# A change to a kernel

A Trainium2 kernel in Tile. Each change is traced through the code before it is run; then its result is given, and at the end why.

## The inputs

From the reference program:

~~~python
D_MODEL = 1024
BATCH = 1
SEQ = 1024
DEPTH = 2
DEC_BATCH = 8
DEC_SEQ = 4
PAST_LEN = 8192
PAGE_SIZE = 128
N_EVEN = (DEPTH + 1) // 2
N_ODD = DEPTH // 2
A_WIDTH = D_MODEL // 2
A_GROUP = 16
A_GROUPS = A_WIDTH // A_GROUP
A_STATE = 64
S5_MIN_STEP = 1e-3
S5_MAX_STEP = 1e-1
B_WIDTH = D_MODEL // 2
B_EXPAND = 128
B_HEADS = B_WIDTH // B_EXPAND
B_KDIM = B_EXPAND
B_VDIM = B_WIDTH // B_HEADS
B_CHUNK = 16
EVEN_SPLITS = tuple(int(s) for s in np.cumsum([A_WIDTH, A_WIDTH, B_WIDTH, B_WIDTH, B_WIDTH]))
EVEN_IN = 2 * A_WIDTH + 4 * B_WIDTH
C_HEAD = 64
C_HEADS = D_MODEL // C_HEAD
C_DECAY_LORA = max(32, int(round(1.8 * D_MODEL ** 0.5 / 32)) * 32)
C_AAA_LORA = max(32, int(round(1.8 * D_MODEL ** 0.5 / 32)) * 32)
C_MV_LORA = max(32, int(round(1.3 * D_MODEL ** 0.5 / 32)) * 32)
C_GATE_LORA = max(32, int(round(0.6 * D_MODEL ** 0.8 / 32)) * 32)
C_VRES_LAYERS = max(N_ODD - 1, 0)
DECAY_SCALE = math.exp(-0.5)
RMS_EPS = 1e-6
GN_EPS = 64e-5
~~~

The reference program's inputs, by name, type and shape:

~~~text
x_prompt: float32 [1, 1024, 1024]
x_sample: float32 [8, 4, 1024]
state_ssm_re: float32 [1, 8, 32, 64]
state_ssm_im: float32 [1, 8, 32, 64]
state_hgrn: float32 [1, 8, 4, 128, 128]
state_wkv: float32 [1, 8, 16, 64, 64]
state_shift: float32 [1, 8, 1024]
norm_w: float32 [2, 1024]
final_norm_w: float32 [1024]
even_w_in: float32 [1, 1024, 3072]
even_w_out: float32 [1, 1024, 1024]
ssm_lambda_re: float32 [1, 32, 64]
ssm_lambda_im: float32 [1, 32, 64]
ssm_log_step: float32 [1, 32]
ssm_b_re: float32 [1, 32, 64, 16]
ssm_b_im: float32 [1, 32, 64, 16]
ssm_c_re: float32 [1, 32, 16, 64]
ssm_c_im: float32 [1, 32, 16, 64]
ssm_d: float32 [1, 32, 16]
ssm_glu_w: float32 [1, 512, 512]
ssm_glu_b: float32 [1, 512]
hgrn_lower_bounds: float32 [1, 512]
hgrn_norm_w: float32 [1, 128]
rw_mix: float32 [1, 6, 1024]
rw_w_rkvz: float32 [1, 4, 1024, 1024]
rw_w0: float32 [1, 1024]
rw_w1: float32 [1, 1024, 64]
rw_w2: float32 [1, 64, 1024]
rw_a0: float32 [1, 1024]
rw_a1: float32 [1, 1024, 64]
rw_a2: float32 [1, 64, 1024]
rw_v0: float32 [0, 1024]
rw_v1: float32 [0, 1024, 32]
rw_v2: float32 [0, 32, 1024]
rw_g1: float32 [1, 1024, 160]
rw_g2: float32 [1, 160, 1024]
rw_k_k: float32 [1, 1024]
rw_k_a: float32 [1, 1024]
rw_r_k: float32 [1, 16, 64]
rw_ln_w: float32 [1, 1024]
rw_ln_b: float32 [1, 1024]
rw_w_o: float32 [1, 1024, 1024]
~~~

## The kernel

This version passes the check below. Parts that the changes do not touch are left out, as marked.

~~~python
import math
from contextlib import ExitStack, contextmanager
import concourse.bass as bass
import concourse.tile as tile
from concourse import mybir
from concourse.masks import make_identity
F32 = mybir.dt.float32
F32R = mybir.dt.float32r
U32 = mybir.dt.uint32
I32 = mybir.dt.int32
AF = mybir.ActivationFunctionType
ALU = mybir.AluOpType
PSUM = bass.MemoryType.PSUM
D = 1024
SEQ = 1024
NB, NS = 8, 4
NT = SEQ + NB * NS
KT = D // 128
CH = 352
NCH = 3
# ... lines 21 to 23 left out
class Builder:
    def __init__(self, tc, I, O, dbg=None):
        self.tc, self.nc, self.I, self.O = tc, tc.nc, I, O
# ... lines 27 to 35 left out
    def dma(self, out, in_):
        self.nc.sync.dma_start(out, in_)
    def evac(self, out, in_, cols, bias_to=None):
        ca, cd = 110 + 0.83 * cols, 80 + 1.04 * cols
        if bias_to == "act" or (bias_to is None and self.load["act"] + ca <= self.load["dve"] + cd):
            self.load["act"] += ca
            return self.nc.scalar.activation(out, in_, AF.Copy)
        self.load["dve"] += cd
        return self.nc.vector.tensor_copy(out, in_)
# ... lines 45 to 69 left out
    def constants(self):
        nc, cp = self.nc, self.cp
        self.ident = cp.tile([128, 128], F32, name="ident")
# ... lines 73 to 92 left out
        ps = self.pp.tile([128, 128], F32, tag="x", name="bc", bufs=6)
# ... lines 94 to 96 left out
        nc, I = self.nc, self.I
# ... lines 98 to 128 left out
    def proj_in(self, xh, xl, order):
        nc = self.nc
        W = self.I["even_w_in"][0]
# ... lines 132 to 157 left out
    def s5_params(self, keep, sp):
        nc, I = self.nc, self.I
        T = lambda name, *sh: sp.tile([128, *sh], F32, name=name)
# ... lines 161 to 174 left out
        V, G = nc.vector, nc.gpsimd
        V.tensor_scalar(out=lr, in0=lr, scalar1=-1e-4, scalar2=None, op0=ALU.min)
        ls = T("ls", 32)
        self.dma(ls[:1], I["ssm_log_step"])
        ps = self.pp.tile([128, 32], F32, tag="x", name="lps", bufs=6)
# ... lines 180 to 203 left out
        V.tensor_tensor(out=lrs, in0=lr, in1=step, op=ALU.mult)
        V.tensor_tensor(out=ang, in0=li, in1=step, op=ALU.mult)
# ... lines 206 to 208 left out
        V.tensor_scalar(out=lrs, in0=lrs, scalar1=8.0, scalar2=None, op0=ALU.mult)
        exp(self.mag8, lrs)
        rounded(rn, ang, 1.0 / (2 * math.pi))
        c1, c2 = 6.28125, 0.0019350051879882812
        minus_multiples(r, rn, ang, (c1, c2, 2 * math.pi - c1 - c2))
        V.tensor_scalar(out=r, in0=r, scalar1=3.1415925, scalar2=-3.1415925, op0=ALU.min, op1=ALU.max)
        sn, hs, cs = T("sn", 32), T("hs", 32), T("cs", 32)
        nc.scalar.activation(sn, r, AF.Sin)
        nc.scalar.activation(hs, r, AF.Sin, scale=0.5)
        V.tensor_tensor(out=cs, in0=hs, in1=hs, op=ALU.mult)
        V.tensor_scalar(out=cs, in0=cs, scalar1=-2.0, scalar2=1.0, op0=ALU.mult, op1=ALU.add)
# ... lines 220 to 233 left out
        V.tensor_tensor(out=pr[:, :, 1], in0=mag, in1=cs, op=ALU.mult)
        V.tensor_tensor(out=pi[:, :, 1], in0=mag, in1=sn, op=ALU.mult)
# ... lines 236 to 242 left out
        V.tensor_tensor(out=den, in0=lr, in1=lr, op=ALU.mult)
        V.tensor_tensor(out=nr, in0=li, in1=li, op=ALU.mult)
        V.tensor_tensor(out=den, in0=den, in1=nr, op=ALU.add)
        V.reciprocal(out=den, in_=den)
        V.tensor_scalar(out=nr, in0=pr[:, :, 1], scalar1=1.0, scalar2=None, op0=ALU.subtract)
        nli = T("nli", 32)
        V.tensor_scalar(out=nli, in0=li, scalar1=-1.0, scalar2=None, op0=ALU.mult)
        cmul(V, cr, ci, (nr, pi[:, :, 1]), (lr, nli))
        V.tensor_tensor(out=cr, in0=cr, in1=den, op=ALU.mult)
        V.tensor_tensor(out=ci, in0=ci, in1=den, op=ALU.mult)
# ... lines 253 to 259 left out
        V.tensor_scalar(out=self.xi, in0=self.xi, scalar1=sgn, scalar2=-1.0, op0=ALU.mult, op1=ALU.mult)
        self.gr, self.gi = K("gr", 32, 9), K("gi", 32, 9)
        V.tensor_scalar(out=self.gr, in0=pr, scalar1=sgn, scalar2=None, op0=ALU.mult)
        V.tensor_scalar(out=self.gi, in0=pi, scalar1=-1.0, scalar2=None, op0=ALU.mult)
        self.a4r, self.a4i = K("a4r", 32), K("a4i", 32)
        V.tensor_copy(self.a4r, pr[:, :, 4])
        V.tensor_scalar(out=self.a4i, in0=pi[:, :, 4], scalar1=sgn, scalar2=-1.0, op0=ALU.mult, op1=ALU.mult)
        V.tensor_scalar(out=sn, in0=sn, scalar1=sgn, scalar2=None, op0=ALU.mult)
# ... lines 268 to 300 left out
        for t, (x, y) in ((self.h0, ("re", "im")), (self.h0s, ("im", "re"))):
            for q in range(2):
                st = sp.tile([128, 128], F32, tag="st", name="st", bufs=2)
# ... lines 304 to 311 left out
    def s5_quarter(self, sp, m):
        nc, I = self.nc, self.I
        V, G = nc.vector, nc.gpsimd
        g0 = 8 * m
        gs = slice(g0, g0 + 8)
        T = lambda name, *sh, bufs=1, dt=F32: sp.tile([128, *sh], dt, tag=name, name=name, bufs=bufs)
# ... lines 318 to 354 left out
        V.tensor_tensor(out=dd[:16], in0=self.ident[:16, :16].unsqueeze(1).broadcast_to([16, 8, 16]),
                        in1=self.dT[:16, gs].unsqueeze(2).broadcast_to([16, 8, 16]), op=ALU.mult)
        V.tensor_tensor(out=KK[:16, :, 0:16], in0=KK[:16, :, 0:16], in1=dd[:16], op=ALU.add)
# ... lines 358 to 384 left out
        f2 = lambda t: t[:].rearrange("p g c -> p (g c)")
        G.tensor_tensor(out=r1, in0=r1, in1=r2, op=ALU.add)
        Ht = T("Ht", 8, 128)
        V.tensor_tensor_scan(out=f2(Ht), data0=f2(dec), data1=f2(r1), initial=0.0, op0=ALU.mult, op1=ALU.add)
        m1, m2, ms = T("r1", 8, 128), T("r2", 8, 128), T("tb", 8, 128)
        G.tensor_tensor(out=m2, in0=Ht, in1=sinn, op=ALU.mult)
        V.tensor_tensor(out=m1, in0=Ht, in1=cosn, op=ALU.mult)
# ... lines 392 to 396 left out
        V.tensor_tensor(out=HP[:, :, 1:128], in0=m1[:, :, 0:127], in1=ms[:, :, 0:127], op=ALU.add)
        V.tensor_tensor(out=self.fin[:, gs].unsqueeze(2), in0=m1[:, :, 127:128], in1=ms[:, :, 127:128], op=ALU.add)
        sf, sg = self.sfin[:, :, gs], T("sg", NB, 8)
        bc = lambda t: t[:, gs].unsqueeze(1).broadcast_to([128, NB, 8])
        V.tensor_tensor(out=sf, in0=self.h0[:, :, gs], in1=bc(self.a4r), op=ALU.mult)
        V.tensor_tensor(out=sg, in0=self.h0s[:, :, gs], in1=bc(self.a4i), op=ALU.mult)
        V.tensor_tensor(out=sf, in0=sf, in1=sg, op=ALU.add)
        V.tensor_tensor(out=sf, in0=sf, in1=sinc[:].rearrange("p g b -> p b g"), op=ALU.add)
# ... lines 405 to 415 left out
    def s5_finish(self, sp):
        nc, O = self.nc, self.O
        ps = self.pp.tile([128, 128], F32, tag="x", name="fps", bufs=6)
        nc.tensor.transpose(ps[:32], self.fin, self.ident)
        ft = sp.tile([128, 128], F32, tag="st", name="st", bufs=2)
# ... lines 421 to 426 left out
            ft = sp.tile([128, 128], F32, tag="st", name="st", bufs=2)
# ... lines 428 to 431 left out
        nc, G, V = self.nc, self.nc.gpsimd, self.nc.vector
        K = lambda name, *sh, dt=F32: kp.tile([128, *sh], dt, name=name)
        f = K("cauf", 128)
        G.affine_select(out=f, in_=self.ones, pattern=[[1, 128]], compare_op=ALU.is_ge, fill=0.0, base=0,
                        channel_multiplier=-1)
# ... lines 437 to 439 left out
        G.affine_select(out=self.bm[:32], in_=self.ones[:32, :NB], pattern=[[-NS, NB]], compare_op=ALU.is_ge, fill=0.0,
                        base=0, channel_multiplier=1)
        G.affine_select(out=self.bm[:32], in_=self.bm[:32], pattern=[[NS, NB]], compare_op=ALU.is_ge, fill=0.0,
                        base=NS - 1, channel_multiplier=-1)
        g = K("cbf", 32)
        V.tensor_tensor(out=g[:32].rearrange("p (b t) -> p b t", t=NS),
                        in0=f[:32, 0:32].rearrange("p (b t) -> p b t", t=NS),
                        in1=self.bm[:32].unsqueeze(2).broadcast_to([32, NB, NS]), op=ALU.mult)
# ... lines 448 to 459 left out
    def hgrn_head(self, sp, h):
        nc, I, O, pp = self.nc, self.I, self.O, self.pp
        V, G, A = nc.vector, nc.gpsimd, nc.scalar
        T = lambda name, *sh, bufs=1, dt=F32: sp.tile([128, *sh], dt, tag=name, name=name, bufs=bufs)
        PS = lambda *sh: pp.tile([128, *sh], F32, tag="x", name="hp", bufs=6)
# ... lines 465 to 467 left out
        S0 = T("hS0", NB, 128)
# ... lines 469 to 471 left out
        A.activation(lf, lf, AF.Exp, scale=-1.0)
        A.activation(lf, lf, AF.Ln, bias=self.one)
        V.scalar_tensor_tensor(out=lf, in0=f, scalar=0.0, in1=lf, op0=ALU.min, op1=ALU.subtract)
        b = T("hb", NT)
        V.tensor_tensor_scan(out=b, data0=self.rs, data1=lf, initial=0.0, op0=ALU.mult, op1=ALU.add)
        G.tensor_tensor(out=f, in0=lf, in1=f, op=ALU.subtract)
# ... lines 478 to 491 left out
        V.tensor_tensor(out=dl, in0=b3[:, :, 127:128], in1=b3[:, :, 111:112], op=ALU.subtract)
        V.tensor_copy(wq[:, 0], r4[:, 0])
        V.tensor_tensor(out=wq[:, 1:8], in0=r4[:, 1:8], in1=dl[:, 0:7].broadcast_to([128, 7, 4]), op=ALU.add)
# ... lines 495 to 498 left out
        V.tensor_tensor(out=v33(b), in0=v33(b), in1=rr[:].unsqueeze(2).broadcast_to([128, 33, 32]), op=ALU.subtract)
# ... lines 500 to 528 left out
        for c in range(2):
# ... lines 530 to 537 left out
            for i in range(4):
                m, cs = 32 * (i + 1), slice(32 * i, 32 * i + 32)
# ... lines 540 to 545 left out
        St = None
        for c in range(2):
            po = PS(4, 128)
            for j in range(4):
# ... lines 550 to 555 left out
                Sn = T("hS", 128, bufs=2)
# ... lines 557 to 560 left out
                St = Sn
# ... lines 562 to 567 left out
        for s in range(NB):
            cs = slice(SEQ + NS * s, SEQ + NS * s + NS)
# ... lines 570 to 584 left out
        for c in range(NCH):
            cs = slice(CH * c, CH * c + CH)
# ... lines 587 to 623 left out
    def proj_out(self, sp, W, src, res, out_d, name):
# ... lines 625 to 631 left out
        for m in range(KT):
# ... lines 633 to 635 left out
            self.dense(w, xh, xl, lambda ps, c0, n: V.tensor_tensor(
                out=r[:, c0:c0 + n], in0=r[:, c0:c0 + n], in1=ps, op=ALU.add))
            self.dma(out_d[m], r)
            self.dump(name, r, m)
    def col_rstd(self, sp, acc, rbc):
        nc = self.nc
        ss = sp.tile([128, 9], F32, tag="ss", name="ss", bufs=1)
        for i in range(9):
            n = 128 if i < 8 else 32
            c0 = 128 * i
            ps = self.pp.tile([128, 1], F32, tag="x", name="nps", bufs=6)
# ... lines 647 to 650 left out
    def norm1(self, kp, sp):
        nc, V, G, A = self.nc, self.nc.vector, self.nc.gpsimd, self.nc.scalar
        acc = sp.tile([128, NT], F32, name="acc")
        hs = []
        for k in range(KT):
            h = sp.tile([128, NT], F32, tag="h1t", name="h1t", bufs=8)
            self.dma(h, self.h1_d[k])
            hs.append(h)
            sq = sp.tile([128, NT], F32, tag="sq", name="sq", bufs=2)
            A.activation(sq, h, AF.Square)
            if k == 0:
                V.tensor_copy(acc, sq)
            else:
                V.tensor_tensor(out=acc, in0=acc, in1=sq, op=ALU.add)
# ... lines 665 to 668 left out
        for k in range(KT):
            x = kp.tile([128, NT], F32, tag="xn1", name="xn1", bufs=8)
            V.scalar_tensor_tensor(out=x, in0=hs[k], scalar=self.nw1[:, k:k + 1], in1=rbc, op0=ALU.mult, op1=ALU.mult)
            self.xn.append(x)
            self.dump("xn1", x, k)
            G.tensor_copy(last[:, k, 0:1], x[:, SEQ - 1:SEQ])
            G.tensor_copy(last[:, k, 1:9].unsqueeze(2), x[:, SEQ:NT].rearrange("p (b t) -> p b t", t=NS)[:, :, NS - 1:NS])
        lo = sp.tile([128, KT, 128], F32, name="lo")
        for q in range(2):
            ps = self.pp.tile([128, 4, 128], F32, tag="x", name="lps", bufs=6)
            for j in range(4):
                nc.tensor.transpose(ps[:9, j], last[:, 4 * q + j], self.ident)
            self.evac(lo[:9, 4 * q:4 * q + 4], ps[:9], 512)
        lf = lo[:].rearrange("p k f -> p (k f)")
        self.dma(self.O["p_shift"][0], lf[0:1])
        self.dma(self.O["s_shift"][0], lf[1:9])
        sl = sp.tile([128, D], F32, name="sl")
        self.dma(sl[:8], self.I["state_shift"][0])
        self.sh = kp.tile([128, KT, NB], F32, name="sh")
        ps = self.pp.tile([128, KT, NB], F32, tag="x", name="sps", bufs=6)
        for k in range(KT):
            nc.tensor.transpose(ps[:, k], sl[:8, 128 * k:128 * k + 128], self.ident[:8, :8])
        self.evac(self.sh, ps, KT * NB)
    def shifted(self, sp, k):
        V, G = self.nc.vector, self.nc.gpsimd
# ... lines 694 to 698 left out
        G.tensor_tensor(out=fst(d), in0=self.sh[:, k].unsqueeze(2), in1=fst(x), op=ALU.subtract)
        return d
    def mixed(self, sp, m):
        xs = []
        for k in range(KT):
            d = self.shifted(sp, k)
            x = d
            self.nc.vector.scalar_tensor_tensor(out=x, in0=d, scalar=self.mix[:, m * KT + k:m * KT + k + 1],
                                                in1=self.xn[k], op0=ALU.mult, op1=ALU.add)
            xs.append(x)
            yield x
    def split_mixed(self, sp, m):
        xh, xl = [], []
        for k, x in enumerate(self.mixed(sp, m)):
# ... lines 713 to 715 left out
            xh.append(a)
            xl.append(b)
        return xh, xl
    def proj1(self, sp):
        nc, I, V, G, A, tc = self.nc, self.I, self.nc.vector, self.nc.gpsimd, self.nc.scalar, self.tc
        def evt(name="ev"):
            return self.ev.tile([128, NT], F32, tag="ev", name=name, bufs=3)
        def cut(t, n=128):
# ... lines 724 to 727 left out
        def second(parts):
# ... lines 729 to 731 left out
            for src, r0, j in parts:
                rs = slice(r0, r0 + src.shape[0])
# ... lines 734 to 739 left out
        def product(ps, w, x, c0, first, last):
            (wh, wl), (xh, xl) = w, x
            cs = slice(c0, c0 + CH)
            nc.tensor.matmul(ps, wh, xh[:, cs], start=first, stop=False)
            nc.tensor.matmul(ps, wh, xl[:, cs], start=False, stop=False)
            nc.tensor.matmul(ps, wl, xh[:, cs], start=False, stop=last)
        hp = tc.high_priority
        lo = evt("lora")
        for nm, m, r0 in (("w", 1, 0), ("a", 4, 64)):
# ... lines 749 to 751 left out
            self.dense(w, xh, xl, (lambda ps, c0, n: A.activation(lo[0:64, c0:c0 + n], ps[:64], AF.Tanh)) if nm == "w" else
                       (lambda ps, c0, n: A.activation(lo[64:128, c0:c0 + n], ps[:64], AF.Copy)), m=64)
        wa = cut(lo)
        for m in range(KT):
            ms = slice(128 * m, 128 * m + 128)
            wh, wl = second([(I["rw_w2"][0, :, ms], 0, 0), (I["rw_a2"][0, :, ms], 64, 0)])
            for r0, bias, dst, name in ((0, self.w0, self.sw_d, "sw"), (64, self.a0, self.a_d, "aa")):
                rs, ev = slice(r0, r0 + 64), evt()
                for c in range(NCH):
                    ps = self.pp.tile([128, CH], F32, tag="d", name="dps", bufs=2)
                    product(ps, (wh[rs, 0], wl[rs, 0]), (wa[0][rs], wa[1][rs]), c * CH, True, True)
                    A.activation(ev[:, c * CH:c * CH + CH], ps, AF.Sigmoid, bias=bias[:, m:m + 1])
                self.dma(dst[m], ev)
                self.dump(name, ev, m)
        for j, m, dst, name in ((1, 2, self.k_d, "k"), (0, 0, self.r_d, "r"), (2, 3, self.v_d, "v"), (3, 5, self.z_d, "z")):
            with hp():
                xh, xl = self.split_mixed(sp, m)
            for t in range(KT):
# ... lines 770 to 772 left out
                self.dense(w, xh, xl, (lambda ps, c0, n: A.activation(ev[:, c0:c0 + n], ps, AF.Silu)) if name == "z" else
                           (lambda ps, c0, n: self.evac(ev[:, c0:c0 + n], ps, n)))
                self.dma(dst[t], ev)
                self.dump(name, ev, t)
                if name == "r":
                    self.rwkv_pre(self.prep, t)
        gs = []
        for c0, n in ((0, 128), (128, 32)):
# ... lines 781 to 783 left out
            self.dense(w, xh, xl, lambda ps, q0, q: A.activation(t[:n, q0:q0 + q], ps[:n], AF.Sigmoid), m=n)
            gs.append(cut(t, n))
        for m in range(KT):
            ms = slice(128 * m, 128 * m + 128)
# ... lines 788 to 790 left out
            for c in range(NCH):
                cs = slice(c * CH, c * CH + CH)
                ps = self.pp.tile([128, CH], F32, tag="d", name="dps", bufs=2)
                product(ps, (wh[:, 0], wl[:, 0]), gs[0], c * CH, True, False)
                product(ps, (wh[:32, 1], wl[:32, 1]), [x[:32] for x in gs[1]], c * CH, False, True)
                V.tensor_tensor(out=ev[:, cs], in0=ev[:, cs], in1=ps, op=ALU.mult)
            self.dma(self.g_d[m], ev)
            self.dump("g", ev, m)
    def rwkv_constants(self, kp):
        nc, G, V, I = self.nc, self.nc.gpsimd, self.nc.vector, self.I
        K = lambda name, *sh, dt=F32: kp.tile([128, *sh], dt, name=name)
# ... lines 802 to 810 left out
        V.tensor_scalar(out=self.omka, in0=vec["k_a"], scalar1=-1.0, scalar2=1.0, op0=ALU.mult, op1=ALU.add)
        self.rwv = vec
# ... lines 813 to 817 left out
        self.cm = K("cm", 2, 64)
        for r in (0, 64):
            for j in range(2):
                G.affine_select(out=self.cm[r:r + 64, j], in_=self.ones[r:r + 64, 0:64], pattern=[[1, 64]],
# ... lines 822 to 824 left out
        for r in (0, 32, 64, 96):
# ... lines 826 to 829 left out
            for j in range(2):
# ... lines 831 to 833 left out
                V.tensor_tensor(out=o.rearrange("p (b t) -> p b t", t=NS), in0=o.rearrange("p (b t) -> p b t", t=NS),
                                in1=self.bm2[r:r + 32].unsqueeze(2).broadcast_to([32, NB, NS]), op=ALU.mult)
# ... lines 836 to 842 left out
        self.SM = [K(f"SM{i}", 5, 32) for i in range(KT)]
        self.PC = [K(f"PC{i}", 24) for i in range(KT)]
    def rwkv_pre(self, sp, p):
        nc, I, O, pp = self.nc, self.I, self.O, self.pp
        V, G, A = nc.vector, nc.gpsimd, nc.scalar
        T = lambda name, *sh, bufs=1, dt=F32: sp.tile([128, *sh], dt, tag=name, name=name, bufs=bufs)
        PS = lambda *sh: pp.tile([128, *sh], F32, tag="x", name="pre", bufs=6)
        c1 = lambda t: t[:, p:p + 1]
        W = self.rwv
        SM, PC = self.SM[p], self.PC[p]
        for hf in range(2):
            c0, n = (0, 512) if hf == 0 else (512, 544)
            gs = slice(c0, c0 + n)
# ... lines 856 to 858 left out
            ZR, BK = T("ZR", 8, 2, 64, bufs=2), T("BK", 8, 2, 64, bufs=2)
            t1, t2, t3, t4 = (T(f"e{i}", 544)[:, :n] for i in range(4))
            A.activation(t1, k, AF.Copy, scale=c1(W["k_k"]))
            A.activation(t2, t1, AF.Square)
            for c in range(0, n, n // 2):
                cs = slice(c, c + n // 2)
                ps = PS(n // 2)
                nc.tensor.matmul(ps, self.blk, t2[:, cs], start=True, stop=True)
                V.tensor_scalar(out=t2[:, cs], in0=ps, scalar1=1e-24, scalar2=None, op0=ALU.max)
            A.activation(t2, t2, AF.Ln, scale=4294967296.0)
            A.activation(t2, t2, AF.Exp, scale=-0.5, bias=self.lnb)
            V.tensor_tensor(out=t1, in0=t1, in1=t2, op=ALU.mult)
            V.tensor_tensor_scan(out=t3, data0=self.rs1[:, gs], data1=sw, initial=0.0, op0=ALU.mult, op1=ALU.add)
            G.tensor_tensor(out=t4, in0=t3, in1=sw, op=ALU.subtract)
            P = sw
            A.activation(P, t3, AF.Exp, scale=-CDEC)
            A.activation(t3, t3, AF.Exp, scale=CDEC)
            A.activation(t4, t4, AF.Exp, scale=-CDEC)
            pr = lambda t: t[:, 0:512].rearrange("p (n c) -> p n c", c=64)
            G.tensor_copy(PC[:, 8 * hf:8 * hf + 8].unsqueeze(2), pr(P)[:, :, 63:64])
            if hf:
                G.tensor_copy(PC[:, 16:24].unsqueeze(2), P[:, 512:544].rearrange("p (b t) -> p b t", t=NS)[:, :, NS - 1:NS])
            def both(e, x, y, main, j):
                e.tensor_tensor(out=main, in0=pr(x), in1=pr(y), op=ALU.mult)
                if hf:
                    e.tensor_tensor(out=SM[:, j], in0=x[:, 512:544], in1=y[:, 512:544], op=ALU.mult)
            both(V, t1, t4, ZR[:, :, 0], 0)
            G.tensor_tensor(out=t1, in0=t1, in1=a, op=ALU.mult)
            both(V, t1, t3, BK[:, :, 0], 3)
            A.activation(a, a, AF.Identity, scale=c1(W["k_a"]), bias=c1(self.omka))
            V.tensor_tensor(out=k, in0=k, in1=a, op=ALU.mult)
            both(V, k, t3, BK[:, :, 1], 4)
            both(V, r, P, ZR[:, :, 1], 1)
            V.scalar_tensor_tensor(out=r, in0=r, scalar=c1(W["r_k"]), in1=k, op0=ALU.mult, op1=ALU.mult)
            self.dma(self.rk_d[p][:, gs], r)
            self.dma(self.zr_d[p][:, 8 * hf:8 * hf + 8], ZR)
            self.dma(self.bk_d[p][:, 8 * hf:8 * hf + 8], BK)
            ps = PS(8, 64)
            for c in range(8):
                for h in range(2):
                    hr = slice(64 * h, 64 * h + 64)
                    nc.tensor.matmul(ps[hr, c], BK[hr, c, 0], ZR[hr, c, 0], start=True, stop=True)
            Nt = T("Nt", 8, 64, bufs=2)
            V.tensor_tensor(out=Nt, in0=ps, in1=self.cm[:, 0].unsqueeze(1).broadcast_to([128, 8, 64]), op=ALU.mult)
            self.dma(self.n_d[p][:, 8 * hf:8 * hf + 8], Nt)
        N, X, tm = T("sN", 32, 32), T("sX", 32, 32), T("sT", 272)
        for hf in range(2):
            for h in range(2):
                q, o = 32 * hf + 16 * h, 32 * hf
                self.dma(N[q:q + 16], self.n_d[p][64 * h + o:64 * h + o + 32, :, o:o + 32].rearrange("s c t -> c s t"))
        E = V if p in self.sub_dve else G
        G.memset(X[:64], 0.0)
        G.memset(X[:64].rearrange("p s t -> p (s t)")[:, 0:1024:33], 1.0)
        for j in range(31):
            n = 31 - j
            w = tm[:64, 0:(j + 1) * n].rearrange("p (s t) -> p s t", t=n)
            E.tensor_tensor(out=w, in0=X[:64, 0:j + 1, j:j + 1].broadcast_to([64, j + 1, n]),
                            in1=N[:64, j, j + 1:32].unsqueeze(1).broadcast_to([64, j + 1, n]), op=ALU.mult)
            E.tensor_tensor(out=X[:64, 0:j + 1, j + 1:32], in0=X[:64, 0:j + 1, j + 1:32], in1=w, op=ALU.subtract)
        self.dma(self.x_d[p], X[:64])
# ... lines 919 to 995 stand in the diff
            A.activation(L[0:64, c, 0:64], px[0:64, 1], AF.Copy, scale=-1.0)
# ... lines 997 to 1059 stand in the diff
        self.dma(self.pc_d[p].rearrange("h b k -> b h k"), pr[:NB].rearrange("p (h k) -> p h k", h=2))
        PB = T("PB", NB, 64)
        for h in range(2):
# ... lines 1063 to 1085 stand in the diff
        G.memset(L, 0.0)
        for h in range(2):
# ... lines 1088 to 1117 stand in the diff
        hs = []
        for k in range(KT):
            h = sp.tile([128, NT], F32, tag="h2t", name="h2t", bufs=8)
            self.dma(h, self.h2_d[k])
            sq = sp.tile([128, NT], F32, tag="sq", name="sq", bufs=2)
            A.activation(sq, h, AF.Square)
            if k == 0:
                V.tensor_copy(acc, sq)
            else:
                V.tensor_tensor(out=acc, in0=acc, in1=sq, op=ALU.add)
            V.tensor_scalar(out=h, in0=h, scalar1=self.fw[:, k:k + 1], scalar2=None, op0=ALU.mult)
            hs.append(h)
        ss = sp.tile([128, 9], F32, name="ss")
        for i in range(9):
            n = 128 if i < 8 else 32
            c0 = 128 * i
            ps = self.pp.tile([128, 1], F32, tag="x", name="nps", bufs=6)
# ... lines 1135 to 1138 left out
            for q in range(2):
                ps = self.pp.tile([128, 512], F32, tag="x", name="yps", bufs=6)
                for j in range(4):
                    nc.tensor.transpose(ps[:n, 128 * j:128 * j + 128], hs[4 * q + j][:, c0:c0 + n], self.ident)
                if q:
                    A.activation(o[:n, 512:1024], ps[:n], AF.Copy, scale=ss[:n, i:i + 1])
                else:
                    V.tensor_scalar(out=o[:n, 0:512], in0=ps[:n], scalar1=ss[:n, i:i + 1], scalar2=None, op0=ALU.mult)
            self.dma(self.O["y_prompt"][0, c0:c0 + 128] if i < 8 else self.O["y_sample"].rearrange("b t d -> (b t) d"), o[:n])
    def build(self):
# ... lines 1149 to 1159 left out
        self.x_d = [dt(f"xd{m}", [64, 32, 32]) for m in range(KT)]
        self.xn_d = [dt(f"xnd{m}", [32, 32, 32]) for m in range(KT)]
# ... lines 1162 to 1164 left out
        self.zr_d = [dt(f"zrd{m}", [128, 16, 2, 64]) for m in range(KT)]
        self.bk_d = [dt(f"bkd{m}", [128, 16, 2, 64]) for m in range(KT)]
        self.rk_d = [dt(f"rkd{m}", [128, NT]) for m in range(KT)]
        with tc.tile_pool(name="cst", bufs=1) as self.cp, tc.tile_pool(name="sm", bufs=1) as self.sm:
            self.constants()
            self.nw0, self.nw1 = self.vec(I["norm_w"][0], "nw0"), self.vec(I["norm_w"][1], "nw1")
            self.mix = self.vec(I["rw_mix"][0].rearrange("m f -> (m f)"), "mix")
            self.w0, self.a0 = self.vec(I["rw_w0"][0], "w0"), self.vec(I["rw_a0"][0], "a0")
            self.fw = self.vec(I["final_norm_w"], "fw")
            self.glub = self.vec(I["ssm_glu_b"][0], "glub")
            with self.dense_pools("a"):
                self.layer0()
            with tc.tile_pool(name="rwk", bufs=1) as rk:
                with self.dense_pools("b"):
# ... lines 1179 to 1189 stand in the diff
                with tc.tile_pool(name="fin", bufs=1) as sp:
                    self.final(sp)
    @contextmanager
    def dense_pools(self, n):
        with ExitStack() as st:
            P = lambda name, **kw: st.enter_context(self.tc.tile_pool(name=name + n, bufs=1, **kw))
            self.pp, self.wp, self.ev, self.xx = P("ps", space=PSUM), P("wp"), P("ev"), P("xx")
            yield
    def layer0(self):
        tc, I = self.tc, self.I
        with tc.tile_pool(name="x0", bufs=1) as xp:
            xh, xl = self.load_x(xp)
        self.proj_in(xh, xl, range(4))
        with tc.tile_pool(name="s5k", bufs=1) as kp:
# ... lines 1204 to 1210 left out
        with tc.tile_pool(name="hgk", bufs=1) as kp, tc.tile_pool(name="hg", bufs=1) as sp:
# ... lines 1212 to 1218 left out
    def layer1_in(self):
        tc = self.tc
        with tc.tile_pool(name="l1", bufs=1) as kp:
            with tc.tile_pool(name="l1n", bufs=1) as sp:
                self.norm1(kp, sp)
            with tc.tile_pool(name="l1p", bufs=1) as sp, tc.tile_pool(name="pre", bufs=1) as self.prep:
# ... lines 1225 to 1233 left out
def kernel(**inputs):
    import numpy as np
    from concourse import bacc
    from concourse.bass_utils import run_bass_kernel_spmd
    nc = bacc.Bacc("TRN2", target_bir_lowering=False, num_devices=1)
    arrays, I, O = {}, {}, {}
    for name in _INS:
        a = np.ascontiguousarray(inputs[name])
        arrays[f"in_{name}"] = a
        I[name] = nc.dram_tensor(f"in_{name}", a.shape, mybir.dt.from_np(a.dtype), kind="ExternalInput").ap()
    for name, shape in _OUTS.items():
        O[name] = nc.dram_tensor(f"out_{name}", shape, F32, kind="ExternalOutput").ap()
    with tile.TileContext(nc) as tc:
        Builder(tc, I, O).build()
    r = run_bass_kernel_spmd(nc, [arrays], core_ids=[0])
    return tuple(r.results[0][f"out_{name}"] for name in _OUTS)
~~~

## The check

Each version is built for the chip and then run in the instruction-level simulator with its race detector on. The run must end, and the outputs must be finite and agree with the reference within bounds. A version can fail by a data race, a semaphore race, a deadlock, NaN or inf, wrong values, a read of memory that it has not written, or a refusal by the build. The simulator fills memory that was never written with NaN and refuses most reads of bytes that still belong to an earlier tile. Tile gives a tile its slot at its first write; tiles of one tag take their slots in the order in which the code first writes them, while other ready work may be reordered; a deadlock over slots is found when the kernel is built. The race detector takes semaphore waits and drains, with what follows from them, as order. Queue order serves between TensorE's matmuls and transposes, except in the row-tile case below; on another engine it does not order a compute instruction's write after an earlier compute instruction's read, whatever the distance. It also counts as data races, when nothing orders them, two engines on one PSUM bank and 32-partition quadrant, reads included; two matmuls from different row tiles of one tiling mode into one bank and quadrant; and two Pool instructions in which different Q7 cores both read or both write the same 16 partitions, the cores being counted from each operand's start partition. A wait on an engine's compute instruction covers its earlier compute instructions. Most reads of SBUF or PSUM bytes last written under another tensor's name are refused, padding included.

## Change 1, to the kernel above

~~~diff
--- before.py
+++ after.py
@@ -919,77 +919,124 @@
         Xn = T("sN", 32, 32)
         A.activation(Xn[:32], X[:32].rearrange("q s t -> q t s"), AF.Copy)
         self.dma(self.xn_d[p], Xn[:32])
-    def rwkv_chain(self, sp, p):
+    def rwkv_run(self, sp):
+        self.DT = [sp.tile([128, 8, 64], F32, name=f"DT{i}") for i in range(6)]
+        for t in self.DT:
+            self.nc.gpsimd.memset(t, 0.0)
+        st = [dict() for _ in range(KT)]
+        prep = [self.rwkv_prep(sp, p, st[p]) for p in range(KT)]
+        chain = [self.rwkv_chain(sp, p, st[p]) for p in range(KT)]
+        tail = [self.rwkv_tail(sp, p, st[p]) for p in range(KT)]
+        def advance(g, n):
+            for _ in range(n):
+                if next(g, self) is self:
+                    return
+        for slot in range(-10, 8 * KT + 22):
+            for p in range(KT):
+                if 0 <= slot - 8 * p < 16:
+                    advance(prep[p], 100)
+                    advance(chain[p], 1)
+            for p in range(KT):
+                if slot - 8 * p >= 16:
+                    advance(tail[p], 2)
+            for p in range(KT):
+                if -9 <= slot - 8 * p < 0:
+                    advance(prep[p], 2)
+        for g in tail:
+            advance(g, 100)
+    def rwkv_prep(self, sp, p, st):
         nc, I, O, pp = self.nc, self.I, self.O, self.pp
         V, G, A = nc.vector, nc.gpsimd, nc.scalar
         T = lambda name, *sh, bufs=1, dt=F32: sp.tile([128, *sh], dt, tag=name, name=name, bufs=bufs)
-        PS = lambda tag, *sh, bufs=2: pp.tile([128, *sh], F32, tag=tag, name=tag, bufs=bufs)
-        c1 = lambda t: t[:, p:p + 1]
-        W, SM, PC = self.rwv, self.SM[p], self.PC[p]
-        ZR, BK, v = T("ZR", 16, 2, 64, bufs=2), T("BK", 16, 2, 64, bufs=2), T("v", NT, bufs=2)
-        self.dma(ZR, self.zr_d[p])
-        self.dma(BK, self.bk_d[p])
+        PS = lambda *sh: pp.tile([128, *sh], F32, tag="m", name="m", bufs=2)
+        SM = self.SM[p]
+        f2 = lambda t: t.rearrange("p a s -> p (a s)")
+        st["v"] = v = T("v", NT, bufs=4)
         self.dma(v, self.v_d[p])
         self.dma(SM[:, 2], self.v_d[p][:, SEQ:NT])
-        DT, DA = self.DT[p % len(self.DT)], T("DA", 32, 32)
+        DA = T("DA", 32, 32)
+        self.dma(DA[:32], self.xn_d[p].rearrange("q t s -> t q s"))
+        for n in ("ZR", "M", "BT", "L", "DT"):
+            st[n] = []
         for hf in range(2):
-            for h in range(2):
-                o = 64 * h + 32 * hf
-                self.dma(DT[o:o + 32, :, 32 * hf:32 * hf + 32],
-                         self.x_d[p][32 * hf + 16 * h:32 * hf + 16 * h + 16].rearrange("c s t -> s c t"))
-        self.dma(DA[:32], self.xn_d[p].rearrange("q t s -> t q s"))
-        M, BT, L = T("M", 16, 2, 2, 64, bufs=2), T("BT", 16, 128, bufs=2), T("L", 16, 128, bufs=2)
-        G.memset(L[0:64], 0.0)
-        f2 = lambda t: t.rearrange("p a s -> p (a s)")
-        for q4 in range(4):
-            pm = [PS("m", 4, 128) for h in range(2)]
-            pt = PS("m", 4, 128)
-            cs = slice(4 * q4, 4 * q4 + 4)
+            cs = slice(8 * hf, 8 * hf + 8)
+            ZR, BK = T("ZR", 8, 2, 64, bufs=5), T("BK", 8, 2, 64, bufs=2)
+            self.dma(ZR, self.zr_d[p][:, cs])
+            self.dma(BK, self.bk_d[p][:, cs])
+            DT = self.DT[(2 * p + hf) % len(self.DT)]
+            for i in range(2):
+                for h in range(2):
+                    q = 32 * i + 16 * h + 8 * hf
+                    o = 64 * h + 32 * i
+                    self.dma(DT[o:o + 32, :, 32 * i:32 * i + 32], self.x_d[p][q:q + 8].rearrange("c s t -> s c t"))
+            M, BT, L = T("M", 8, 2, 2, 64, bufs=5), T("BT", 8, 128, bufs=5), T("L", 8, 128, bufs=5)
+            G.memset(L[0:64], 0.0)
+            for n, t in (("ZR", ZR), ("M", M), ("BT", BT), ("L", L), ("DT", DT)):
+                st[n].append(t)
+            yield
+            for q4 in range(2):
+                pm = [PS(4, 128) for h in range(2)]
+                c4 = slice(4 * q4, 4 * q4 + 4)
+                for j in range(4):
+                    for h in range(2):
+                        hr = slice(64 * h, 64 * h + 64)
+                        nc.tensor.matmul(pm[h][:, j], f2(BK[hr, 4 * q4 + j]), f2(ZR[hr, 4 * q4 + j]), start=True, stop=True)
+                for h in range(2):
+                    V.tensor_tensor(out=M[:, c4, h].rearrange("p c a t -> p c (a t)"), in0=pm[h],
+                                    in1=f2(self.cm[:]).unsqueeze(1).broadcast_to([128, 4, 128]), op=ALU.mult)
+                yield
+                pt = PS(4, 128)
+                for j in range(4):
+                    nc.tensor.transpose(pt[:, j], f2(BK[:, 4 * q4 + j]), self.ident)
+                self.evac(BT[:, c4], pt, 512)
+                yield
+            pt = PS(4, 128)
             for j in range(4):
-                c = 4 * q4 + j
-                for h in range(2):
-                    hr = slice(64 * h, 64 * h + 64)
-                    nc.tensor.matmul(pm[h][:, j], f2(BK[hr, c]), f2(ZR[hr, c]), start=True, stop=True)
-                nc.tensor.transpose(pt[:, j], f2(BK[:, c]), self.ident)
-            for h in range(2):
-                V.tensor_tensor(out=M[:, cs, h].rearrange("p c a t -> p c (a t)"), in0=pm[h],
-                                in1=f2(self.cm[:]).unsqueeze(1).broadcast_to([128, 4, 128]), op=ALU.mult)
-            self.evac(BT[:, cs], pt, 512)
-        for q8 in range(2):
-            pt = PS("m", 4, 128)
-            for j in range(4):
-                t0 = 512 * q8 + 128 * j
+                t0 = 512 * hf + 128 * j
                 nc.tensor.transpose(pt[:, j], v[:, t0:t0 + 128], self.ident)
             for j in range(2):
-                self.evac(L[64:128, 8 * q8 + j:8 * q8 + 8:2], pt[64 * j:64 * j + 64], 512)
-        Y1 = T("Y1", 16, 32)
-        ps = PS("m", 16, 32)
-        for h in range(2):
-            for c in range(16):
-                nc.tensor.matmul(ps[64 * h + 32:64 * h + 64, c], M[0:32, c, h, 0, 32:64], DA[0:32, 16 * h + c], start=True, stop=True)
-        for h in range(2):
-            self.evac(Y1[64 * h + 32:64 * h + 64], ps[64 * h + 32:64 * h + 64], 512)
-        ps = PS("m", 16, 32)
-        for h in range(2):
-            o = 64 * h
-            for c in range(16):
-                nc.tensor.matmul(ps[o:o + 32, c], Y1[o + 32:o + 64, c], DT[o + 32:o + 64, c, 32:64], start=True, stop=True)
-        for h in range(2):
-            o = 64 * h
-            A.activation(DT[o:o + 32, :, 32:64], ps[o:o + 32], AF.Copy, scale=-1.0)
-        y = T("y", NT, bufs=2)
+                self.evac(L[64:128, j:8:2], pt[64 * j:64 * j + 64], 512)
+            yield
+            Y1 = T("Y1", 8, 32)
+            ps = PS(8, 32)
+            for h in range(2):
+                o = 64 * h + 32
+                for c in range(8):
+                    nc.tensor.matmul(ps[o:o + 32, c], M[0:32, c, h, 0, 32:64], DA[0:32, 16 * h + 8 * hf + c], start=True, stop=True)
+            for h in range(2):
+                self.evac(Y1[64 * h + 32:64 * h + 64], ps[64 * h + 32:64 * h + 64], 256)
+            yield
+            ps = PS(8, 32)
+            for h in range(2):
+                o = 64 * h
+                for c in range(8):
+                    nc.tensor.matmul(ps[o:o + 32, c], Y1[o + 32:o + 64, c], DT[o + 32:o + 64, c, 32:64], start=True, stop=True)
+            for h in range(2):
+                o = 64 * h
+                A.activation(DT[o:o + 32, :, 32:64], ps[o:o + 32], AF.Copy, scale=-1.0)
+            yield
+    def rwkv_chain(self, sp, p, st):
+        nc, pp = self.nc, self.pp
+        V, G, A = nc.vector, nc.gpsimd, nc.scalar
+        w = p % 2
+        T = lambda name, *sh, bufs: sp.tile([128, *sh], F32, tag=f"{name}{w}", name=f"{name}{w}", bufs=bufs)
+        PS = lambda tag, *sh, bufs: pp.tile([128, *sh], F32, tag=f"{tag}{w}", name=f"{tag}{w}", bufs=bufs)
+        PC = self.PC[p]
+        st["y"] = y = sp.tile([128, NT], F32, tag="y", name="y", bufs=4)
         S = None
         hrs = [slice(64 * h, 64 * h + 64) for h in range(2)]
-        for c in range(16):
-            px, pus = PS(f"x{p % 2}", 3, 64, bufs=2), PS(f"u{p % 2}", 2, 64, bufs=1)
+        for cc in range(16):
+            c = cc % 8
+            ZR, M, BT, L, DT = (st[n][cc // 8] for n in ("ZR", "M", "BT", "L", "DT"))
+            px, pus = PS("x", 3, 64, bufs=2), PS("u", 2, 64, bufs=1)
             for h in range(2):
-                nc.tensor.matmul(px[hrs[h], 0], M[:, c, h, 0], L[:, c, hrs[h]], start=True, stop=c == 0)
-            if c:
+                nc.tensor.matmul(px[hrs[h], 0], M[:, c, h, 0], L[:, c, hrs[h]], start=True, stop=cc == 0)
+            if cc:
                 for h in range(2):
                     nc.tensor.matmul(px[hrs[h], 0], ZR[hrs[h], c, 0], S[hrs[h]], start=False, stop=True)
-                SP = T(f"SP{p % 2}", 64, bufs=2)
-                G.tensor_scalar(out=SP, in0=S, scalar1=PC[:, c:c + 1], scalar2=None, op0=ALU.mult)
-            x = T(f"x{p % 2}", 64, bufs=2)
+                SP = T("SP", 64, bufs=2)
+                G.tensor_scalar(out=SP, in0=S, scalar1=PC[:, cc:cc + 1], scalar2=None, op0=ALU.mult)
+            x = T("xs", 64, bufs=2)
             V.tensor_copy(x, px[:, 0])
             nc.tensor.matmul(px[0:64, 1], DT[0:64, c], x[0:64], start=True, stop=True)
             nc.tensor.matmul(pus[64:128, 0], DT[64:128, c], x[64:128], start=True, stop=True)
@@ -997,63 +1044,74 @@
             V.tensor_scalar(out=L[0:64, c, 64:128], in0=pus[64:128, 0], scalar1=-1.0, scalar2=None, op0=ALU.mult)
             for h in range(2):
                 nc.tensor.matmul(pus[hrs[h], 1], BT[:, c, hrs[h]], L[:, c, hrs[h]], start=True, stop=True)
-            Sn = T(f"St{p % 2}", 64, bufs=3)
-            if c:
-                V.scalar_tensor_tensor(out=Sn, in0=pus[:, 1], scalar=PC[:, c:c + 1], in1=SP, op0=ALU.mult, op1=ALU.add)
+            Sn = T("St", 64, bufs=3)
+            if cc:
+                V.scalar_tensor_tensor(out=Sn, in0=pus[:, 1], scalar=PC[:, cc:cc + 1], in1=SP, op0=ALU.mult, op1=ALU.add)
             else:
-                V.tensor_scalar(out=Sn, in0=pus[:, 1], scalar1=PC[:, c:c + 1], scalar2=None, op0=ALU.mult)
-            if c:
+                V.tensor_scalar(out=Sn, in0=pus[:, 1], scalar1=PC[:, cc:cc + 1], scalar2=None, op0=ALU.mult)
+            if cc:
                 for h in range(2):
                     nc.tensor.matmul(px[hrs[h], 2], S[hrs[h]], ZR[hrs[h], c, 1], start=True, stop=False)
             for h in range(2):
-                nc.tensor.matmul(px[hrs[h], 2], L[:, c, hrs[h]], M[:, c, h, 1], start=c == 0, stop=True)
-            A.activation(y[:, 64 * c:64 * c + 64], px[:, 2], AF.Copy)
+                nc.tensor.matmul(px[hrs[h], 2], L[:, c, hrs[h]], M[:, c, h, 1], start=cc == 0, stop=True)
+            A.activation(y[:, 64 * cc:64 * cc + 64], px[:, 2], AF.Copy)
             S = Sn
-        pt = PS("m", 128)
-        nc.tensor.transpose(pt[:64], S, self.ident)
+            st["S"] = S
+            yield
+    def rwkv_tail(self, sp, p, st):
+        nc, I, O, pp = self.nc, self.I, self.O, self.pp
+        V, G, A = nc.vector, nc.gpsimd, nc.scalar
+        T = lambda name, *sh, bufs=1: sp.tile([128, *sh], F32, tag=name, name=name, bufs=bufs)
+        PS = lambda *sh: pp.tile([128, *sh], F32, tag="m", name="m", bufs=2)
+        c1 = lambda t: t[:, p:p + 1]
+        W, y, v = self.rwv, st["y"], st["v"]
+        pt = PS(128)
+        nc.tensor.transpose(pt[:64], st["S"], self.ident)
         fs = T("fs", 128)
         self.evac(fs[:64], pt[:64], 128)
         self.dma(O["p_wkv"][0, 0, 2 * p:2 * p + 2].rearrange("h v k -> v h k"), fs[:64].rearrange("p (h k) -> p h k", h=2))
-        self.rwkv_sample(sp, p, SM, PC, y)
+        yield
+        yield from self.rwkv_sample(sp, p, self.SM[p], self.PC[p], y)
         self.dump("y_rw", y, p)
         g, bon, sq = T("pg", NT), T("pb", NT), T("pq", NT)
         self.dma(g, self.g_d[p])
         self.dma(bon, self.rk_d[p])
-        for c in range(NCH):
-            cs = slice(CH * c, CH * c + CH)
-            ps = PS("m", CH)
+        cut = [slice(CH * c, CH * c + CH) for c in range(NCH)]
+        for cs in cut:
+            ps = PS(CH)
             nc.tensor.matmul(ps, self.blk, bon[:, cs], start=True, stop=True)
             V.tensor_tensor(out=v[:, cs], in0=v[:, cs], in1=ps, op=ALU.mult)
-        for c in range(NCH):
-            cs = slice(CH * c, CH * c + CH)
-            ps = PS("m", CH)
+        yield
+        for cs in cut:
+            ps = PS(CH)
             nc.tensor.matmul(ps, self.blkm, y[:, cs], start=True, stop=True)
             V.tensor_tensor(out=y[:, cs], in0=y[:, cs], in1=ps, op=ALU.subtract)
         A.activation(sq, y, AF.Square)
+        yield
         rst = T("pb", NT)
-        for c in range(NCH):
-            cs = slice(CH * c, CH * c + CH)
-            ps = PS("m", CH)
+        for cs in cut:
+            ps = PS(CH)
             nc.tensor.matmul(ps, self.blkm, sq[:, cs], start=True, stop=True)
             A.activation(rst[:, cs], ps, AF.Ln, bias=self.gneps)
         A.activation(rst, rst, AF.Exp, scale=-0.5)
+        yield
         V.scalar_tensor_tensor(out=y, in0=y, scalar=c1(W["ln_w"]), in1=rst, op0=ALU.mult, op1=ALU.mult)
         V.scalar_tensor_tensor(out=y, in0=y, scalar=c1(W["ln_b"]), in1=v, op0=ALU.add, op1=ALU.add)
-        V.tensor_tensor(out=y, in0=y, in1=g, op=ALU.mult)
+        G.tensor_tensor(out=y, in0=y, in1=g, op=ALU.mult)
         self.dma(self.o_d[p], y)
         self.dump("out1", y, p)
     def rwkv_sample(self, sp, p, SM, PC, y):
         nc, I, O, pp = self.nc, self.I, self.O, self.pp
         V, G, A = nc.vector, nc.gpsimd, nc.scalar
         T = lambda name, *sh, bufs=1, dt=F32: sp.tile([128, *sh], dt, tag=name, name=name, bufs=bufs)
-        PS = lambda tag, *sh, bufs=2: pp.tile([128, *sh], F32, tag=tag, name=tag, bufs=bufs)
+        PS = lambda *sh: pp.tile([128, *sh], F32, tag="m", name="m", bufs=2)
         hrs = [slice(64 * h, 64 * h + 64) for h in range(2)]
         st = I["state_wkv"][0, :, 2 * p:2 * p + 2]
         S0, Sk = T("S0", NB, 64), T("S0k", NB, 128)
         self.dma(S0, st.rearrange("b h v k -> (h v) b k"))
         for h in range(2):
             self.dma(Sk[:64, :, hrs[h]], st[:, h].rearrange("b v k -> v b k"))
-        pt = PS("m", 128)
+        pt = PS(128)
         nc.tensor.transpose(pt[:NB], PC[:, 16:24], self.ident)
         pr = T("pr", 128)
         self.evac(pr[:NB], pt[:NB], 128)
@@ -1063,23 +1121,26 @@
             src = self.pc_d[p][h]
             self.dma(PB[hrs[h]], bass.AP(tensor=src.tensor, offset=src.offset, ap=[[0, 64], [1, NB * 64]]))
         S0T = T("S0T", NB, 64)
-        ps = PS("m", NB, 64)
+        ps = PS(NB, 64)
         for b in range(NB):
             nc.tensor.transpose(ps[:, b], Sk[:64, b], self.ident[:64, :64])
         self.evac(S0T, ps, 512)
-        ps = PS("m", 2, 32)
+        yield
+        ps = PS(2, 32)
         for h in range(2):
             for b in range(NB):
                 ts = slice(NS * b, NS * b + NS)
                 nc.tensor.matmul(ps[hrs[h], :, ts], S0T[hrs[h], b], SM[hrs[h], 0:2, ts], start=True, stop=True)
         ZS = T("ZS", 64)
         self.evac(ZS, ps[:].rearrange("p a t -> p (a t)"), 64)
-        ps = PS("m", 2, 32)
+        yield
+        ps = PS(2, 32)
         for h in range(2):
             nc.tensor.matmul(ps[hrs[h]], SM[hrs[h], 3:5].rearrange("p a s -> p (a s)"), SM[hrs[h], 0:2], start=True, stop=True)
         Ms = T("Ms", 2, 32)
         V.tensor_tensor(out=Ms, in0=ps, in1=self.cms, op=ALU.mult)
-        pt = PS("m", 2, 128)
+        yield
+        pt = PS(2, 128)
         nc.tensor.transpose(pt[:64, 0], SM[:, 3:5].rearrange("p a s -> p (a s)"), self.ident)
         nc.tensor.transpose(pt[:32, 1], SM[:, 2], self.ident)
         L, BKm = T("Ls", 128), T("BKm", NB, 64)
@@ -1088,30 +1149,35 @@
             V.tensor_copy(L[64 * h + 32:64 * h + 64, hrs[h]], pt[:32, 1, hrs[h]])
             V.tensor_tensor(out=BKm[hrs[h]], in0=pt[:64, 0, hrs[h]].unsqueeze(1).broadcast_to([64, NB, 64]),
                             in1=self.bm2[:64].unsqueeze(2).broadcast_to([64, NB, 64]), op=ALU.mult)
-        ps = PS("m", 64)
+        yield
+        ps = PS(64)
         for h in range(2):
             nc.tensor.matmul(ps[hrs[h]], Ms[hrs[h]].rearrange("p a t -> p (a t)"), L[hrs[h], hrs[h]], start=True, stop=False)
             nc.tensor.matmul(ps[hrs[h]], ZS[hrs[h]], self.ident[hrs[h], hrs[h]], start=False, stop=True)
         x = T("xs", 64)
         self.evac(x, ps, 64)
+        yield
         u = x
         for i in range(NS - 1):
-            ps = PS("m", 64)
+            ps = PS(64)
             for h in range(2):
                 nc.tensor.matmul(ps[hrs[h]], Ms[64 * h:64 * h + 32].rearrange("p a t -> p (a t)"), u[64 * h:64 * h + 32],
                                  start=True, stop=True)
             u = T("us", 64, bufs=2)
             V.tensor_tensor(out=u, in0=x, in1=ps, op=ALU.subtract)
+            yield
         for h in range(2):
             G.tensor_scalar(out=L[64 * h:64 * h + 32, hrs[h]], in0=u[64 * h:64 * h + 32], scalar1=-1.0, scalar2=None, op0=ALU.mult)
-        ps = PS("m", 32)
+        yield
+        ps = PS(32)
         nc.tensor.matmul(ps, L, Ms[:, 1], start=True, stop=True)
         V.tensor_tensor(out=y[:, SEQ:NT], in0=ZS[:, 32:64], in1=ps, op=ALU.add)
-        ps = PS("m", NB, 64)
+        ps = PS(NB, 64)
         nc.tensor.matmul(ps, L, BKm, start=True, stop=True)
         V.tensor_tensor(out=S0, in0=S0, in1=ps, op=ALU.add)
         G.tensor_tensor(out=S0, in0=S0, in1=PB, op=ALU.mult)
         self.dma(O["s_wkv"][0, :, 2 * p:2 * p + 2].rearrange("b h v k -> (h v) b k"), S0)
+        yield
     def final(self, sp):
         nc, V, G, A = self.nc, self.nc.vector, self.nc.gpsimd, self.nc.scalar
         acc = sp.tile([128, NT], F32, name="acc")
@@ -1179,11 +1245,7 @@
                     self.rwkv_constants(rk)
                     self.layer1_in()
                 with tc.tile_pool(name="rw", bufs=1) as sp, tc.tile_pool(name="rwps", bufs=1, space=PSUM) as self.pp:
-                    self.DT = [sp.tile([128, 16, 64], F32, name=f"DT{i}") for i in range(2)]
-                    for t in self.DT:
-                        nc.gpsimd.memset(t, 0.0)
-                    for p in range(KT):
-                        self.rwkv_chain(sp, p)
+                    self.rwkv_run(sp)
             with self.dense_pools("c"):
                 with tc.tile_pool(name="po2", bufs=1) as sp:
                     self.proj_out(sp, I["rw_w_o"][0], self.o_d, self.h1_d, self.h2_d, "h2")
~~~

### Trace

1. The diff, hunk by hunk.
- Hunk 1: `rwkv_chain` is split into the generators `rwkv_prep`, `rwkv_chain` and `rwkv_tail`, interleaved by `rwkv_run`. There are six `DT` tiles [128,8,64]. ZR, M, BT and L become half tiles with bufs=5, BK has bufs=2, v and y have bufs=4. PSUM tags are "m", x0/x1 and u0/u1.
- Hunk 2: the chain uses `cc` for PC and y. The tail gains yields, and the last multiply moves to GpSimd.
- Hunks 3 and 4: `rwkv_sample` gains yields, and its `PS` calls drop the argument "m".
- Hunk 5: `build` calls `rwkv_run`.

2. Schedule. Let d = slot − 8p.
- Prep yields six times per half, twelve in all. From d = −9 at two per slot it ends at d = −4, with its half 1 starting at d = −6.
- The chain does `cc` = d for d = 0..15.
- The tail runs from d = 16. Its yields are 1 + (4 + 1 + 3 + 1 + 1 = 10) + 3 = 14. The last segment runs on advance 15, at d = 23.
- For p = 7 that is slot 79, while the range ends at 77. `for g in tail: advance(g, 100)` finishes it.
- The tail reads `st["y"]` and `st["S"]` at d = 16, after chain d = 15 has set them.

3. PSUM space. "m" takes 2 banks, x0 and x1 take 2 each, u0 and u1 take 1 each. The total is 8 of 8. `PS(4,128)` is 2 KiB, one bank.

4. Does "m" with two slots deadlock across generators? Each yield follows the evacuation of every "m" tile opened in its segment. `pm` holds two tiles and both are read by `V.tensor_tensor(out=M[...])` before `yield`. `pt` now sits in its own segment. No "m" tile stays open across a yield.

5. SBUF slots in code order.
- ZR, M, BT and L halves are numbered 2p+hf. Half 2p is released after slot 8p+7 and half 2p+1 after slot 8p+15.
- Half 2p is written from slot 8p−9 and needs half 2p−5 = 2(p−3)+1, which is free after slot 8p−9. In that slot the chain loop precedes the prep loop, so its last reader is already traced.
- Half 2p+1 is written from 8p−6 and needs half 2(p−2), free after 8p−9.
- v(p) at 8p−9 needs v(p−4), last read at 8(p−4)+23 = 8p−9. The tail loop comes before the prep loop, so the order holds.
- y(p) at 8p needs y(p−4), finished at 8p−9.
- Tails do not overlap. Tail 6 ends at slot 71 and tail 7 starts at 72, so the bufs=1 tags (fs, S0, pg, pb) pass in order.
- `St` bufs=3: chain p+2 starts in slot 8p+16 ahead of tail p's transpose of `st["S"]`. It takes one of the two other slots, and no cycle forms.
- DT index (2p+hf) % 6 is reused by p+3 from slot 8p+15 (hf 0, last read 8p+7) and 8p+18 (hf 1, last read 8p+15). Both writes follow the reads.

6. SBUF space per partition, in bytes.
- DT 6×2048 = 12288; v 4×4224 = 16896; y 16896; DA 4096.
- ZR 5×4096 = 20480; BK 8192; M 5×8192 = 40960; BT 20480; L 20480; Y1 1024.
- SP, xs, St: 2×(512+512+768) = 3584.
- pg, pb, pq 12672; fs 512.
- Sample: S0 2048, S0k 4096, pr 512, PB 2048, S0T 2048, ZS 256, Ms 256, Ls 512, BKm 2048, xs 256, us 512, total 14592.
- The sum is 193152, about 188.6 KiB. The old pool had ZR 16384, BK 16384, M 32768, BT 16384, L 16384, DT 8192, v and y 16896 and Y1 2048, so it was about 32 KiB smaller.
- The limit is about 208 KiB, which leaves about 19,700 for `cst`, `sm` and `rwk`. SM and PC take 8×(640+96) = 5888. The other constants stand partly in left-out lines, so the total cannot be formed; the visible part fits.

7. Indices.
- Row q of `x_d` is 32·i + 16·h + chunk. The new `q = 32 * i + 16 * h + 8 * hf` with 8 rows gives chunks 8hf..8hf+7. For hf=1, i=1, h=1 that is rows 56..63, in range.
- `DA[0:32, 16 * h + 8 * hf + c]` reaches at most column 31.
- `L[64:128, j:8:2]` takes token block `t0 = 512 * hf + 128 * j`, matching the half.
- DT's lower-left block comes from the memset, and the upper-right block is rewritten by `A.activation` on every use.
- The values agree with the old code.

8. Row tiles in one bank: the Y1 product, `ps = PS(8, 32)`. Both h use operands at partitions 0:32, a single row tile, and write quadrants 1 and 3. The second product uses rows 32:64 and 96:128 into quadrants 0 and 2. These are different row tiles but different quadrants, so the rule is not met.

9. Engines on that bank. The two `evac` calls may land on ScalarE and VectorE, but they read quadrants 1 and 3. Tile also serializes any same-bank pair of two engines within a tile. For the `v` transposes, the evacs read `pt[0:64]` and `pt[64:128]`, which are disjoint quadrants.

10. Does slot reuse of "m" let two row tiles meet?
- `pm[0]` (rows 0:64) and `pm[1]` (rows 64:128) are separate live tiles and so sit in separate banks.
- A later tile takes a bank only after the earlier tile is released, and the release depends on its evacuation, which waited for the matmuls.
- In the chain, `px[0:64, 1]` and `pus[64:128, 0]` remain in separate tiles. The zero-region order on `px` (slices 0, 1, 2, each group closed before the next `start`) is unchanged.

11. GpSimd neighbours.
- `G.tensor_tensor(out=y, in0=y, in1=g)` has all operands in SBUF at partition 0, which is legal. It follows VectorE's write of y and precedes the DMA, both tracked dependencies.
- Other Pool instructions touching y do not exist. Those on `g` do not exist either.
- `G.memset(L[0:64])`, the `SP` products and the DT memsets all start at partition 0 on distinct tiles.
- PC is read by Pool from partition 0 for two chains, on `self.PC[p]` of different p.
- The sample's `L[64h:64h+32]` writes keep their order relative to the `Ls` memset, with VectorE steps between.

12. Names. The chain's tag becomes `xs0`/`xs1`, distinct from the sample's `xs`. Each L half gets a memset on 0:64 and two evacs on 64:128 before the chain's first read. M, BT and Y1 are written over exactly the ranges read.

13. Weighing. No certain fault appears. Two possible ones remain. The first is an SBUF refusal, since the pool grows by about 32 KiB and the constants are only partly visible. The second is a slot deadlock from the tight reuse of v and of the bufs=5 tags. The riskiest new access is `st["v"] = v = T("v", NT, bufs=4)`, whose slot is freed in the same slot number. It is closed by the `advance(tail[p], 2)` loop standing before the `advance(prep[p], 2)` loop. The forecast is a pass.

Verdict before the run: it passes the check (chance of passing: 70 in 100).

### Result

The version passed the check.

## Why change 1 passed

A near version deadlocked:

~~~text
DeadlockException: Deadlock detected!
Tile Ls_13780 (needed by I-13782, InstMemset from kernel.py::1147) is waiting for a slot of tag 'Ls' (without tag= or offset=, a tile's tag is its name) of pool 'rw' (bufs=1); all of that tag's slots are held by Ls_13090.
Tile v_12841 (needed by I-12842, InstDMACopy from kernel.py::37) is waiting for a slot of tag 'v' (without tag= or offset=, a tile's tag is its name) of pool 'rw' (bufs=3); all of that tag's slots are held by v_11720, v_11913, v_12285.
[cut]
~~~

From that version to this one:

~~~diff
--- before.py
+++ after.py
@@ -952,5 +952,5 @@
         SM = self.SM[p]
         f2 = lambda t: t.rearrange("p a s -> p (a s)")
-        st["v"] = v = T("v", NT, bufs=3)
+        st["v"] = v = T("v", NT, bufs=4)
         self.dma(v, self.v_d[p])
         self.dma(SM[:, 2], self.v_d[p][:, SEQ:NT])
@@ -1023,5 +1023,5 @@
         PS = lambda tag, *sh, bufs: pp.tile([128, *sh], F32, tag=f"{tag}{w}", name=f"{tag}{w}", bufs=bufs)
         PC = self.PC[p]
-        st["y"] = y = sp.tile([128, NT], F32, tag="y", name="y", bufs=3)
+        st["y"] = y = sp.tile([128, NT], F32, tag="y", name="y", bufs=4)
         S = None
         hrs = [slice(64 * h, 64 * h + 64) for h in range(2)]
~~~

The tightest place was the lifetime of `v` under the interleaving in `rwkv_run`. Prep p loads v(p) at slot 8p−9, and the last read (`in1=v` in the tail's fifteenth advance) comes at slot 8p+23. The deciding rule comes from the check's description of Tile, not from a skill page: a tile takes its slot at its first write, and tiles of one tag are first written in code order.

With `T("v", NT, bufs=4)`, v(p) needs v(p−4), last read at 8p−9. The tail loop precedes the prep loop in that slot, so the holder's readers all come earlier in the code.

With `bufs=3`, v(p) needs v(p−3), last read at 8p−1. The message shows this wait: v_12841, likely p = 3, waits on v_11720, v_11913 and v_12285.

The diff also raises `y` from three slots to four. By the same count that line does not decide: y(p) is first written at 8p, and y(p−3) is last read at 8p−1.

The message is cut, so the rest of the cycle is likely, not named. Prep p's `v` transposes take an "m" tile at slot 8p−7 and need v(p). Tail p−3's "m" tiles from 8p−6 on queue behind it, so v(p−3) is never released. Ls_13090, likely that stalled tail's tile, then blocks Ls_13780. That deadlock was found in the build and gave no program. Behaviour on a chip: not run.

The trace in hindsight. Step 5 decided it: v(p−4) is last read at 8p−9, in the tail loop ahead of prep.

False counts:
- Step 2, "six times per half, twelve in all": eight and sixteen.
- Step 2, "ends at d = −4", "starting at d = −6": last segment at d = −2, half 1 at d = −5.
- Step 2, "range ends at 77": 85, so tail 7 finishes inside the loop at slot 79.
- Step 5, "from 8p−6" and "8p+18": 8p−5 and 8p+19; both orders still hold.

Step 7 also mixes two loops: the `j` of `L[64:128, j:8:2]` picks the 64-token half `pt[64 * j:64 * j + 64]` of all four blocks, not block `t0`. The match to the half `hf` still holds.

Step 6 rested on left-out constants. The pass settles both doubts of step 13, SBUF space and slot deadlock.

To carry over. When generators are interleaved into a software pipeline in Tile, count the yields to place each shared tag's first write and last read on the slot schedule. Where a tag's tiles are freed in the order of their first writes, as those of `v` are here, check that the tile `bufs` first writes earlier has its last reader traced before the new first write.
